# A change to a kernel

A Trainium2 kernel in raw Bass. Each change is traced through the code before it is run; then its result is given, and at the end why.

## The inputs

From the reference program:

~~~python
D_MODEL = 1024
BATCH = 1
SEQ = 512
DEPTH = 2
HEAD_DIM = 64
A_HEADS = 6
A_PATTERNS = ((128, 1), (512, 4), (2048, 16))
B_HEADS = 6
C_Q_HEADS = 6
C_KV_HEADS = 2
C_GROUP = C_Q_HEADS // C_KV_HEADS
C_WINDOW = 128
N_BRANCHES = 3
A_WIDTH = A_HEADS * HEAD_DIM
B_WIDTH = B_HEADS * HEAD_DIM
C_Q_WIDTH = C_Q_HEADS * HEAD_DIM
C_KV_WIDTH = C_KV_HEADS * HEAD_DIM
IN_SIZES = (A_WIDTH, A_WIDTH, A_WIDTH, B_WIDTH, B_WIDTH, B_WIDTH, B_HEADS,
            C_Q_WIDTH, C_KV_WIDTH, C_KV_WIDTH, N_BRANCHES * D_MODEL)
IN_COLS = sum(IN_SIZES)
BLOCK = 128
ROPE_THETA = 10000.0
RMS_EPS = 1e-6
NEG_INF = -1e30
PEER_HEADS = 8
PEER_DK = 256
PEER_DK_HALF = PEER_DK // 2
N_KEYS = 128
N_EXPERTS = N_KEYS * N_KEYS
PEER_TOPK = 16
PEER_CHUNK = 128
kernel_name = "hybrid_dilated_fox_swasink_peer"
_drawn_inputs = setup_inputs
def setup_inputs(seed: int = 0) -> dict:
    key = jax.random.key(seed)
    ks = jax.random.split(key, 18)
    f32 = jnp.float32
    def nrm(k, shape, scale):
        return jax.random.normal(k, shape, f32) * scale
    return {
        "x": nrm(ks[0], (BATCH, SEQ, D_MODEL), 1.0),
        "positions": jnp.broadcast_to(jnp.arange(SEQ, dtype=jnp.int32), (BATCH, SEQ)),
        "norm1_g": 1.0 + nrm(ks[1], (DEPTH, D_MODEL), 0.05),
        "w_in": nrm(ks[2], (DEPTH, D_MODEL, IN_COLS), D_MODEL ** -0.5),
        "b_forget": 2.0 + nrm(ks[3], (DEPTH, B_HEADS), 0.5),
        "sinks": nrm(ks[4], (DEPTH, C_Q_HEADS), 0.5),
        "b_gate": nrm(ks[5], (DEPTH, N_BRANCHES, D_MODEL), 0.1),
        "w_br_a": nrm(ks[6], (DEPTH, A_WIDTH, D_MODEL), A_WIDTH ** -0.5),
        "w_br_b": nrm(ks[7], (DEPTH, B_WIDTH, D_MODEL), B_WIDTH ** -0.5),
        "w_br_c": nrm(ks[8], (DEPTH, C_Q_WIDTH, D_MODEL), C_Q_WIDTH ** -0.5),
        "w_out": nrm(ks[9], (DEPTH, D_MODEL, D_MODEL), D_MODEL ** -0.5),
        "norm2_g": 1.0 + nrm(ks[10], (DEPTH, D_MODEL), 0.05),
        "peer_wq": nrm(ks[11], (DEPTH, D_MODEL, PEER_HEADS * PEER_DK), D_MODEL ** -0.5),
        "peer_k1": nrm(ks[12], (DEPTH, N_KEYS, PEER_DK_HALF), PEER_DK_HALF ** -0.5),
        "peer_k2": nrm(ks[13], (DEPTH, N_KEYS, PEER_DK_HALF), PEER_DK_HALF ** -0.5),
        "peer_u": nrm(ks[14], (DEPTH, N_EXPERTS, D_MODEL), D_MODEL ** -0.5),
        "peer_v": nrm(ks[15], (DEPTH, N_EXPERTS, D_MODEL), PEER_HEADS ** -0.5),
        "final_g": 1.0 + nrm(ks[16], (D_MODEL,), 0.05),
    }
def setup_inputs(seed=0):
    import zlib
    import numpy as np
    out = dict(_drawn_inputs(seed))
    spreads = {}
    factors = {'sinks': 5.131}
    for name, (base, spread) in spreads.items():
        noise = np.random.default_rng([zlib.crc32(name.encode()), seed]).standard_normal(out[name].shape)
        drawn = base * np.exp(spread * noise) if base else spread * noise
        out[name] = __import__('jax').numpy.asarray(drawn.astype(out[name].dtype))
    for name, factor in factors.items():
        out[name] = (out[name] * factor).astype(out[name].dtype)
    return out
~~~

## The kernel

This version passes the check below. Parts that the changes do not touch are left out, as marked.

~~~python
from contextlib import ExitStack
import numpy as np
import concourse.bass as bass
from concourse import mybir
ALU = mybir.AluOpType
ACT = mybir.ActivationFunctionType
F32 = mybir.dt.float32
F32R = mybir.dt.float32r
I32 = mybir.dt.int32
U32 = mybir.dt.uint32
AX = mybir.AxisListType
P = 128
T, D = 512, 1024
NT, NK = T // P, D // P
DH = 64
HEADS = 6
HP = HEADS // 2
TOPK = 16
PH = 8
RMS_EPS = 1e-6
SCALE = DH ** -0.5
MASKED = -1e30 / SCALE
CW = 2048
KV_CHUNKS, KV_COLS = 2, 4 * DH
KVW = NK // 2 * KV_COLS
PROJ_CHUNKS, PROJ_PARTS, PROJ_COLS = 4, 2, 454
F_COL, QA_COL, VA_COL = 0, 2 * HEADS, 2 * HEADS + 5 * P
OUT_PARTS = 2
EARLY, EARLY_CHUNKS = 4, 2
C_ATT, C_MRG, C_OUT, C_WQ, C_U, C_V = KV_CHUNKS + HP * PROJ_CHUNKS, NK * 3, 4, PH, 64, 64
# ... lines 31 to 33 left out
P_U = P_WQ + C_WQ // 2
P_V = P_U + C_U // 2
PAIRS = P_V + C_V // 2
# ... lines 37 to 39 left out
HB, F_BANK = (0, 1, 2, 4, 5, 6), 3
# ... lines 41 to 46 left out
TURN_BANK, O_BANK, GATE_BANK = 2, 3, 4
OUT_BANK = (2, 3, 0, 1), (4, 5, 6, 7)
PRE_SLOTS = 2
SLOTS = PRE_SLOTS + 2 * NW
FILLED = SLOTS - 1
PROJ_GROUPS = PROJ_CHUNKS * NT * NK // 2
EARLY_GROUPS, EARLY_FIRST, EARLY_LAST = EARLY * NK, 3, 5
SPLIT_HI_AT, SPLIT_LO_AT = {0: 0, 3: 1, 6: 2, 9: 3}, {1: 0, 4: 1, 7: 2, 10: 3}
LAST_HI_AT, LAST_LO_AT = {0: 0, 7: 1}, {1: 0, 8: 1}
# ... lines 56 to 64 stand in the diff
TD = NDT * P
ROWED = NT - 1
E = 32
TU = TD - E
# ... lines 69 to 99 stand in the diff
PI_BELOW = float(np.nextafter(np.float32(np.pi), np.float32(0)))
def wait_alone(eng, sem, value, passed):
    eng.wait_ge(sem, value)
    eng.sem_inc(passed, 1)
class Count:
    def __init__(self, sem):
        self.sem, self.n = sem, 0
# ... lines 107 to 110 left out
class Chain:
    def __init__(self, eng, sem, before, per, passed=None):
        self.eng, self.sem, self.before, self.per, self.n = eng, sem, before, per, 0
        self.passed = passed
    def __call__(self, ins):
        self.n += 1
        ins.then_inc(self.sem, 1)
        if self.passed:
            wait_alone(self.eng, self.sem, self.before + self.n, self.passed)
        else:
            self.eng.wait_ge(self.sem, self.before + self.n)
    def end(self):
        assert self.n == self.per, (self.n, self.per)
# ... lines 124 to 128 left out
def early_groups(i):
    if i <= PRE_SLOTS:
        return EARLY_FIRST * i
    spread = EARLY_GROUPS - EARLY_FIRST * PRE_SLOTS - EARLY_LAST
    return EARLY_GROUPS if i > SLOTS else EARLY_FIRST * PRE_SLOTS + spread * (i - PRE_SLOTS) // (SLOTS - PRE_SLOTS)
def merge_chunk(M):
    return EARLY_CHUNKS + M // 2 if M < EARLY else M
def blocks(br, qi):
# ... lines 137 to 143 stand in the diff
            return to.enter_context(nc.sbuf_tensor(name, shape, dt))
        def sem(name):
            return ctx.enter_context(nc.semaphore(name))
        ps = [ctx.enter_context(nc.psum_tensor(f"bank{i}", [P, T], F32)) for i in range(8)]
        h = sb("h", [P, NT, D])
        xT_hi, xT_lo = sb("xT_hi", [P, NK, T], F32R), sb("xT_lo", [P, NK, T], F32R)
        raw = [sb(f"raw{s}", [P, CW]) for s in range(2)]
# ... lines 151 to 156 stand in the diff
        final_g = raw[1][:, 0:D]
        bgate = sb("bgate_sb", [P, DEPTH, 3 * NK])
# ... lines 159 to 164 left out
        zero_r = sb("zero_r", [P, T], F32R)
# ... lines 166 to 174 left out
        kv = sb("kv", [P, NT, 4, 2, DH], to=heads)
# ... lines 176 to 186 left out
        acc, part = sb("acc", [P, T], to=merge), sb("part", [P, T], to=merge)
# ... lines 188 to 190 left out
        start = ExitStack()
        select_in = sb("select_in", [P, 2, P], to=start)
# ... lines 193 to 199 stand in the diff
        ids_e = sb("ids_e", [P, E], U32)
        act_e, g_e, w_e = sb("act_e", [P, E]), sb("g_e", [P, E]), sb("w_e", [P, E])
# ... lines 202 to 211 left out
        idx_t = sb("idx_t", [P, NT, 2, P], to=find)
        g_t, g_sum = sb("g_t", [P, NT, P], to=find), sb("g_sum", [P, NT * PH], to=find)
        find.close()
        table = ExitStack()
# ... lines 216 to 230 stand in the diff
        dve_passed, pool_passed, sp_passed, act_passed = (
            sem(n) for n in ("dve_passed", "pool_passed", "sp_passed", "act_passed"))
        raw_in = [sem(f"raw_in{s}") for s in range(2)]
        hi_done, lo_done, w_used = sem("hi_done"), sem("lo_done"), sem("w_used")
        hi0_done, lo0_done = sem("hi0_done"), sem("lo0_done")
        tables_link, tables_ready, angle_ready = sem("tables_link"), sem("tables_ready"), sem("angle_ready")
# ... lines 237 to 240 left out
        kv_ev, kv_link, v_copied, sink_link = sem("kv_ev"), sem("kv_link"), sem("v_copied"), sem("sink_link")
# ... lines 242 to 248 left out
        gate_ps, br_ps, sig_done, gated, acc_link, mg_hi_done, mg_lo_done, out_ps = (
            sem(n) for n in ("gate_ps", "br_ps", "sig_done", "gated", "acc_link", "mg_hi_done", "mg_lo_done", "out_ps"))
        q_ev, sc_ps, sc_ev = sem("q_ev"), sem("sc_ps"), sem("sc_ev")
        topk_link, look_link, shift_ready, exp_ready, idx_done, g_done, idx_ps, idx_ev = (
            sem(n) for n in ("topk_link", "look_link", "shift_ready", "exp_ready", "idx_done", "g_done", "idx_ps", "idx_ev"))
# ... lines 254 to 261 stand in the diff
        oh_done, g_ps, g_ev = sem("oh_done"), sem("g_ps"), sem("g_ev")
        gate_out = [sem(f"gate_out{s}") for s in range(2)]
        gate_ld = [sem(f"gate_ld{s}") for s in range(2)]
        act_ld = [sem(f"act_ld{s}") for s in range(2)]
        prod_done, w_hi_done, w_done, y_ps = (
            sem(n) for n in ("prod_done", "w_hi_done", "w_done", "y_ps"))
        final_in, out_ready, stored = sem("final_in"), sem("out_ready"), sem("stored")
# ... lines 269 to 275 stand in the diff
        block = ctx.enter_context(nc.Block())
        @block.sync
        def _(sp):
            for tt in X_TILES[0]:
                sp.dma_start(h[:, tt], a["x"][:, tt]).then_inc(x_in[tt], 16)
# ... lines 281 to 283 left out
            for l in range(DEPTH):
                lp, done = l * PAIRS, l * C_V
# ... lines 286 to 309 left out
                for s in range(KV_CHUNKS):
                    sp.wait_ge(lo_done, 2 * lp + s + 1)
# ... lines 312 to 318 stand in the diff
                    load_raw(lp + P_V - 5 + j // 2, j % 2)
                wait_alone(sp, g_ps, GROUPS * (l + 1) + G_RING, sp_passed)
# ... lines 321 to 341 left out
        def _(pool):
# ... lines 343 to 347 left out
            for l in range(DEPTH):
# ... lines 349 to 373 left out
                                           ALU.subtract).then_inc(lo_done if i else lo0_done, 1)
                wait_alone(pool, lo_done, 2 * (lp + P_U + J_G) + CR, pool_passed)
# ... lines 376 to 386 stand in the diff
        def _(act):
            def split_hi(p, s, n=CW):
                act.wait_ge(raw_in[s], 16 * p + 16)
                act.wait_ge(w_used, 2 * p + s + 1)
                act.activation(hi[s][:, 0:n], raw[s][:, 0:n], ACT.Copy).then_inc(hi_done, 1)
            def ahead(p, s, n=CW):
                split_hi(p + s, 1 - s, n)
            def tile(tt):
                return slice(tt * P, tt * P + P)
# ... lines 396 to 403 left out
            def squares(q):
                act.activation(rms[:, 0:1], eps[:], ACT.Sqrt)
                link = Chain(act, square_link, 2 * NT * q, 2 * NT)
# ... lines 407 to 417 left out
            for l in range(DEPTH):
# ... lines 419 to 449 left out
                for c in range(PROJ_CHUNKS):
                    p, s = lp + KV_CHUNKS // 2 + c // 2, c % 2
                    ahead(p, s)
                    if c == 3:
                        link = Chain(act, f_act, 2 * l, 2)
# ... lines 455 to 572 left out
                for st in range(FIND_STEPS):
                    if st + 1 not in HALVED:
                        ahead(lp + P_U + st // 2, st % 2)
                    if st == EXP_STEP:
                        act.wait_ge(shift_ready, l + 1)
                        act.dma_start(x_e[E_ROWS], a["norm_rows"][l, E_ROWS]).then_inc(norm_e_in, 16)
                        act.activation(g_t[:], g_t[:], ACT.Exp).then_inc(exp_ready, 1)
                    for i in range(2):
                        gelu(st // 2, st % 2, i)
                        if st + 2 in HALVED:
# ... lines 583 to 597 stand in the diff
                def store_gates(w):
                    act.wait_ge(g_ev, l * GROUPS + (w + 1) * PER_SLICE + G_RING)
                    act.dma_start(gate_d[w], gate_s[:, w % 2].rearrange("p i t -> p (i t)")).then_inc(gate_out[w % 2], 16)
                def onehots(q, n):
                    slot = q % G_RING
                    act.wait_ge(g_ps, l * GROUPS + q + 1)
                    for r in range(G_TOK):
                        t = q * G_TOK + r
                        last = act.activation(onehot[:, slot, r, 1], iota[:], ACT.Square, scale=-1.0, bias=idx2T[:, t:t + 1])
                    last.then_inc(oh_act_link, 1)
                    act.wait_ge(oh_act_link, n)
                    act.activation(onehot[:, slot, :, 1], onehot[:, slot, :, 1], ACT.Relu, scale=-1.0,
                                   bias=one[:, 0:1]).then_inc(oh_act_done, 1)
                for st in range(G_STEPS):
# ... lines 612 to 629 stand in the diff
                    act.wait_ge(w_used, 2 * (lp + P_V) + k + 1)
                    act.activation(w_hi[:, s], act_in[:, s], ACT.Copy).then_inc(w_hi_done, 1)
                with act.Fori(J_TAIL, C_U // 2) as j:
                    for s in range(2):
                        ahead(lp + P_U + j, s)
                        gelu(j, s, 0)
# ... lines 636 to 658 stand in the diff
            def split_lo(p, s, n=CW):
                dve.wait_ge(hi_done, 2 * p + s + 1)
                dve.tensor_tensor(lo[s][:, 0:n], raw[s][:, 0:n], hi[s][:, 0:n].bitcast(F32), ALU.subtract).then_inc(lo_done, 1)
            def ahead(p, s, n=CW):
                split_lo(p + s, 1 - s, n)
            dve.sem_inc(lo_done, CR)
# ... lines 665 to 669 left out
            def angles():
                link = Chain(dve, tables_link, 0, 12)
# ... lines 672 to 710 left out
            for l in range(DEPTH):
# ... lines 712 to 721 left out
                def rotate(link, rot, n, op):
                    ts = slice(op // 6 * 2, op // 6 * 2 + 2)
                    t1, t2 = rot[:, ts, :, 0], rot[:, ts, :, 1]
                    s_b, c_b = bc(sin[:, ts], 2, n), bc(cos[:, ts], 2, n)
                    t1s, t2s = (turned[:, i, 0:2 * n * 32].rearrange("p (t r d) -> p t r d", t=2, r=n) for i in range(2))
                    dst, a_, b_, how = ((t2s, t2, s_b, ALU.mult), (t1s, t1, s_b, ALU.mult), (t1, t1, c_b, ALU.mult),
                                        (t2, t2, c_b, ALU.mult), (t1, t1, t2s, ALU.subtract), (t2, t2, t1s, ALU.add))[op % 6]
                    link(dve.tensor_tensor(dst, a_, b_, how))
                for s in range(KV_CHUNKS):
# ... lines 731 to 743 stand in the diff
                for c in range(PROJ_CHUNKS):
                    if c == 3:
                        dve.wait_ge(f_ps, l + 1)
                        f_chain(dve.tensor_scalar(fg[:, 0], ps[F_BANK][0:F_ROWS, :], bforget[:, l:l + 1], None, ALU.add))
                        f_chain(dve.scalar_tensor_tensor(out=fg[:, 1], in0=fg[:, 0], scalar=-1.0, in1=fg[:, 0],
# ... lines 749 to 754 stand in the diff
                        rotate(link, rot, 6, op)
                link.end()
# ... lines 757 to 761 left out
                def attention(hp, last):
# ... lines 763 to 801 left out
                    for w in range(NW):
                        maxima(w)
                        at = LAST_LO_AT if last else SPLIT_LO_AT
# ... lines 805 to 849 left out
                for n in range(C_OUT):
                    s = n % 2
                    ahead(lp + P_OUT + n // 2, s)
                    for tt in range(NT if s else 0):
# ... lines 854 to 858 left out
                        hv = h[:, tt, r * T:(r + 1) * T]
# ... lines 860 to 863 left out
                                row_scale(2 * l + 1, tt - 1)
                row_scale(2 * l + 1, NT - 1)
# ... lines 866 to 872 stand in the diff
                    at = {}
                    for r in rows:
                        at[r] = found(dve.max(v(r)[:, 0:8], src(r)))
                    for r in rows:
                        dve.wait_ge(topk_link, at[r])
# ... lines 878 to 918 left out
                next_chunk = HALVED.stop
                def low_half():
                    if next_chunk == HALVED.stop:
                        wait_alone(dve, lo_done, 2 * (lp + P_U) + next_chunk + CR, dve_passed)
                    split_lo(lp + P_U + next_chunk // 2, next_chunk % 2)
                    return next_chunk + 1
                groups = lambda ap: ap.rearrange("p (x h k) -> p x h k", h=PH, k=TOPK)
                of_place = top_i[:].rearrange("p t x (h k) -> p (t x) h k", h=PH)
# ... lines 927 to 933 stand in the diff
                        dve.wait_ge(look_link, put.get(a - 2, looked.n))
                        at[a] = looked(dve.tensor_scalar(chosen[a % 2], slot_f, float(a), None, ALU.is_equal))
                    if a > 1:
# ... lines 937 to 943 stand in the diff
                looked(dve.tensor_reduce(g_sum[:], g_, AX.X, ALU.add))
                dve.wait_ge(look_link, looked.n)
                looked(dve.reciprocal(g_sum[:], g_sum[:]))
                for tt in range(NT):
                    dve.tensor_copy(idx_t[:, tt].rearrange("p x n -> p (x n)"), found_i[:, tt * 2 * P:(tt + 1) * 2 * P]).then_inc(idx_done, 1)
# ... lines 949 to 957 left out
                quarter = lambda kq: slice(kq * E, (kq + 1) * E)
# ... lines 959 to 965 left out
                dve.tensor_scalar(ids_e[:], w_e[:], P * P * l, None, ALU.add).then_inc(ids_done, 1)
                def extra_tokens():
                    dve.wait_ge(norm_e_in, 16 * (l + 1))
                    extra(dve.scalar_tensor_tensor(out=x_e[E_ROWS], in0=h[E_ROWS, E_TILE], scalar=rstd[E_ROWS, E_TILE:E_TILE + 1],
                                                   in1=x_e[E_ROWS], op0=ALU.mult, op1=ALU.mult))
                    for kq in range(KQ - 1):
# ... lines 972 to 994 stand in the diff
                for st in range(C_U - FIND_STEPS):
                    p, s = lp + P_U + J_G + st // 2, st % 2
# ... lines 997 to 1010 stand in the diff
                            dve.tensor_tensor(o[:, :, 1], bc(iota[:], 1, G_TOK), bc(idx2T[:, q * G_TOK:(q + 1) * G_TOK], 2, P),
                                              ALU.is_equal)
                        for r in range(G_TOK):
                            t = slice(q * G_TOK + r, q * G_TOK + r + 1)
                            last = dve.tensor_scalar(o[:, r, 0], iota[:], idx1T[:, t], gT[:, t], ALU.is_equal, ALU.mult)
                        last.then_inc(oh_done, 1)
# ... lines 1017 to 1023 stand in the diff
                    s, k, v = c % 2, l * C_V + c, l * V_LOADS + c // V_CHUNKS
# ... lines 1025 to 1029 left out
                    dve.tensor_tensor(a_, a_, g_in, ALU.mult).then_inc(prod_done, 1)
                    dve.wait_ge(w_hi_done, k + 1)
                    dve.tensor_tensor(w_lo[:, s], act_in[:, s], w_hi[:, s].bitcast(F32), ALU.subtract).then_inc(w_done, 1)
                weigh_step(0)
                assert n == U_ROW_OPS
# ... lines 1035 to 1044 stand in the diff
                assert n == ROW_OPS
                dve.wait_ge(row_done, ROW_OPS * (l + 1))
# ... lines 1047 to 1057 stand in the diff
        @block.tensor
        def _(pe):
            pe.sem_inc(w_used, CR)
            pe.sem_inc(sc_ps, CR)
            pe.sem_inc(idx_ps, 1)
# ... lines 1063 to 1066 left out
            def take(p, s):
                pe.wait_ge(lo_done, 2 * p + s + 1 + CR)
            def product(dst, a_, b_, first, last):
                pe.matmul(dst, a_[0], b_[0], start=first, stop=False)
                pe.matmul(dst, a_[0], b_[1], start=False, stop=False)
                return pe.matmul(dst, a_[1], b_[0], start=False, stop=last)
            def chunk(s, width, k):
                return [x[:, 0:k * width].rearrange("p (k c) -> p k c", k=k) for x in (hi[s], lo[s])]
            def at(pair, *ix):
                return [x[(slice(None), *ix)] for x in pair]
            xT = (xT_hi, xT_lo)
            def tile(tt):
                return slice(tt * P, tt * P + P)
# ... lines 1080 to 1093 left out
            with pe.Fori(0, DEPTH) as l:
# ... lines 1095 to 1236 left out
                for M in range(C_MRG):
# ... lines 1238 to 1241 left out
                    if M < EARLY:
                        w, first = chunk(s, P, 2 * HP), M % 2 * HP
                    else:
                        w, first = chunk(s, P, NK + HP), NK
# ... lines 1246 to 1300 left out
                def experts(j, s, i, first=0, end=NK, halved=None):
                    k = l * C_U + 2 * j + s
                    if first == 0:
                        if halved is not None and i == 0:
                            pe.wait_ge(lo0_done, len(HALVED) * l + halved - 1)
                        elif halved is not None or i == 0:
                            take(lp + P_U + j, s)
                        pe.wait_ge((gelu0, gelu1)[i], k + 1)
                    w = chunk(s, P, 2 * NK)
                    for kk in range(first, end):
                        last = product(ps[i][:, 0:TU], at(w, i * NK + kk), at(xT, kk, slice(0, TU)), kk == 0, kk == NK - 1)
                    if end == NK:
                        last.then_inc(w_used if i else u0_ps, 1)
                for st in range(FIND_STEPS):
                    for i in range(2):
                        experts(st // 2, st % 2, i, halved=st if st in HALVED else None)
# ... lines 1317 to 1326 stand in the diff
                        pe.wait_ge(oh_act_done, by_act)
                    pe.wait_ge(g_ev, q + 1)
                    for r in range(G_TOK):
# ... lines 1330 to 1385 stand in the diff
    dist = t + (T - P) - s
    count = ((dist >= 0) & (dist <= P)).astype(np.float64)
    for dil in (4, 16):
        count += (dist >= 0) & (dist % dil == 0)
    mask_a = np.where(count > 0, np.log(np.maximum(count, 1)) / SCALE, MASKED)
    mask_b = np.where(dist >= 0, 0.0, MASKED)
    d2 = t + P - np.arange(2 * P)[None, :]
    mask_c = np.where((d2 >= 0) & (d2 < P), 0.0, MASKED)
    select = np.zeros((P, 2, P))
# ... lines 1395 to 1402 stand in the diff
           peer_wq, peer_k1, peer_k2, peer_u, peer_v, final_g):
    depth = w_in.shape[0]
    A = HEADS * DH
    at, n = {}, 0
    for name, size in (("qa", A), ("ka", A), ("va", A), ("qb", A), ("kb", A), ("vb", A), ("f", HEADS),
                       ("qc", A), ("kc", 2 * DH), ("vc", 2 * DH), ("gate", 3 * D)):
        at[name] = n
# ... lines 1410 to 1412 left out
    for l in range(depth):
# ... lines 1414 to 1419 left out
        for hp in range(HP):
# ... lines 1421 to 1427 left out
            part = np.zeros((NK, P, PROJ_PARTS * PROJ_COLS), np.float32)
            first = F_COL if hp == 0 else QA_COL
            part[:, :, first:first + len(cols)] = w[:, :, cols]
            part = part.reshape(2, NK // 2, P, PROJ_PARTS, PROJ_COLS).transpose(3, 0, 2, 1, 4)
# ... lines 1432 to 1480 left out
~~~

## The check

Each version is built for the chip and then run in the instruction-level simulator with its race detector on. The run must end, and the outputs must be finite and agree with the reference within bounds. A version can fail by a data race, a semaphore race, a deadlock, NaN or inf, wrong values, a read of memory that it has not written, or a refusal by the build. The simulator fills memory that was never written with NaN and refuses most reads of bytes that still belong to an earlier tile. The race detector takes semaphore waits and drains, with what follows from them, as order. Queue order serves between TensorE's matmuls and transposes, except in the row-tile case below; on another engine it does not order a compute instruction's write after an earlier compute instruction's read, whatever the distance. It also counts as data races, when nothing orders them, two engines on one PSUM bank and 32-partition quadrant, reads included; two matmuls from different row tiles of one tiling mode into one bank and quadrant; and two Pool instructions in which different Q7 cores both read or both write the same 16 partitions, the cores being counted from each operand's start partition. A wait on an engine's compute instruction covers its earlier compute instructions. Most reads of SBUF or PSUM bytes last written under another tensor's name are refused, padding included.

## Change 1, to the kernel above

~~~diff
--- before.py
+++ after.py
@@ -56,9 +56,9 @@
 EVICT_AT = {4: [(0, 0), (0, 1)], 5: [(0, 2)], 6: [(0, 3)], 10: [(1, 0)], 11: [(1, 1)], 12: [(1, 2), (1, 3)]}
 ROPE_AT = (8, 9, 11)
 X_TILES = (3, 0, 1, 2), (0, 1, 2, 3)
-X_BANKS = ((6, 7, 0, 1), (2, 3), (4, 5), ()), ((0, 1, 2, 3, 4), (5,), (6,), (7,))
-FIND_STEPS = 16
-EXP_STEP, IDX_AT = 9, {14: (0,), 15: (1, 2)}
+X_BANKS = ((0, 1, 2, 3), (4, 5), (6, 7), ()), ((0, 1, 2, 3, 4), (5,), (6,), (7,))
+FIND_STEPS = 14
+EXP_STEP, IDX_AT = 7, {13: (0, 1, 2)}
 NEAR, FAR = 4, 4
 CANDS = NEAR * TOPK + (TOPK - NEAR) * FAR
 NDT = NT - 1
@@ -69,31 +69,34 @@
 KQ = P // E
 E_TILE, E_ROWS = NDT - 1, slice(P - E, P)
 G_RING, G_PER_STEP, G_TOK = 4, 3, 4
-GROUPS = TD // G_TOK
-G_STEPS = GROUPS // G_PER_STEP
+GROUPS = TU // G_TOK
+G_STEPS = -(-GROUPS // G_PER_STEP)
+G_SHORT = G_STEPS * G_PER_STEP - GROUPS
 J_G = FIND_STEPS // 2
 J_TAIL = J_G + G_STEPS // 2
 SLICE = 32
-SLICES = TD // SLICE
+SLICES = TU // SLICE
 PER_SLICE = SLICE // G_TOK
 V_LOADS, I_PER_LOAD = 16, 8
 V_CHUNKS = C_V // V_LOADS
 NR = 7
-ROW_OPS = E + 2 * P
-G_ROWS, TAIL_STEPS = 3, C_U - FIND_STEPS - G_STEPS
-ROWS_IN_G = G_ROWS * (G_STEPS - 1)
-FIRST_ROWS = 104
-U_ROW_OPS = E + FIRST_ROWS
-TAIL_ROWS = U_ROW_OPS - ROWS_IN_G
+ROW_OPS = 2 * (E + P)
+U_ROW_OPS = E + P
+ROWS_IN_G, TAIL_STEPS = 96, C_U - FIND_STEPS - G_STEPS
 V_ROW_OPS = ROW_OPS - U_ROW_OPS
 V_ROW_CHUNKS = C_V - 2
-E_GELU, E_WEIGH, E_TURN, E_COPY = 12, 14, 20, 24
+OH_PER_LAYER = 2 * G_STEPS - G_SHORT + 1
+V_BLOCKS = (2, 3, 4, 5, 6, 7, 0, 1)
+E_GELU, E_WEIGH = 12, 14
 OH_ACT = (1, 2)
 HALF = CW // 2
+def group(st, b):
+    return st * G_PER_STEP + b - G_SHORT
+def by_act(st, b):
+    return 2 * st + b - G_SHORT + 1
 HALVED = range(2, 10)
-LOOK_PER_CHUNK = 3
+LOW_HALF_AT = (4, 7, 10, 12)
 GATE_PARTS = 4
-FIRST_PAIR, REST_PAIR = 0, 8
 TWO_PI = 2 * np.pi
 ROUND = 1.5 * 2.0 ** 23
 PI_PARTS = (6.28125, 0.00193500518798828125, TWO_PI - 6.28125 - 0.00193500518798828125)
@@ -137,7 +140,7 @@
     return list(range(max(0, qi - 1) if br == 2 else 0, qi + 1))
 def build(nc, a, out):
     DEPTH = a["bgate"].shape[1]
-    act_d = nc.dram_tensor("act_d", (C_U, P, 2 * TD), F32, kind="Internal").ap()
+    act_d = nc.dram_tensor("act_d", (C_U, P, 2 * TU), F32, kind="Internal").ap()
     gate_d = nc.dram_tensor("gate_d", (SLICES, P, P * SLICE), F32, kind="Internal").ap()
     with ExitStack() as ctx:
         def sb(name, shape, dt=F32, to=ctx):
@@ -151,6 +154,7 @@
         hi = [sb(f"hi{s}", [P, CW], F32R) for s in range(2)]
         lo = [sb(f"lo{s}", [P, CW], F32R) for s in range(2)]
         ident, iota = sb("ident_sb", [P, P]), sb("iota_sb", [P, P])
+        spread = sb("spread_sb", [P, P])
         mask = {0: sb("mask_a", [P, T]), 1: sb("mask_b", [P, T]), 2: sb("mask_c", [P, 2 * P])}
         select = sb("select_sb", [P, 2, P], F32R)
         norm_g = sb("norm_g", [P, 2 * DEPTH, NK])
@@ -193,7 +197,7 @@
         start.close()
         idx1T, idx2T = sb("idx1T", [P, TD]), sb("idx2T", [P, TD])
         gT = sb("gT", [P, TD])
-        act_s = sb("act_s", [P, 2, 2, TD])
+        act_s = sb("act_s", [P, 2, 2, TU])
         x_row = sb("x_row", [P, D])
         ids = sb("ids", [P, P], U32)
         act_row, g_row, w_row = sb("act_row", [P, P]), sb("g_row", [P, P]), sb("w_row", [P, P])
@@ -216,15 +220,16 @@
         gate_s = sb("gate_s", [P, 2, P, SLICE], to=table)
         onehot = sb("onehot", [P, G_RING, G_TOK, 2, P], to=table)
         rows = sb("rows", [P, NR + 1, D], to=table)
-        x_e = rows[:, NR]
+        x_e = y_e = rows[:, NR]
         scores = rows[:].rearrange("p r d -> p (r d)").rearrange("p (h b t n) -> p h b t n", h=PH, b=2, t=NT)
         slot_f, found_i = rows[:, 0], rows[:, 1].bitcast(U32)
         chosen = [rows[:, 2], rows[:, 3]]
         table.close()
         weigh = ExitStack()
         gate_in = sb("gate_in", [P, 2, SLICES, I_PER_LOAD, SLICE], to=weigh)
-        w_lo, w_hi = sb("w_lo", [P, 2, 2, TD], F32R, weigh), sb("w_hi", [P, 2, 2, TD], F32R, weigh)
-        act_in = sb("act_in", [P, 2, 2, TD], to=weigh)
+        w_lo, w_hi = sb("w_lo", [P, 2, 2, TU], F32R, weigh), sb("w_hi", [P, 2, 2, TU], F32R, weigh)
+        act_in = sb("act_in", [P, 2, 2, TU], to=weigh)
+        yT = gate_in[:, 0].rearrange("p q i t -> p (q i t)").rearrange("p (k t) -> p k t", k=NK)
         weigh.close()
         first_in, ident_in, consts_in = sem("first_in"), sem("ident_in"), sem("consts_in")
         x_in = [sem(f"x_in{t}") for t in range(NT)]
@@ -254,8 +259,9 @@
         u0_ps, gelu0, gelu1 = sem("u0_ps"), sem("gelu0"), sem("gelu1")
         norm_in, x_row_done, ids_done, row_done = (sem(n) for n in ("norm_in", "x_row_done", "ids_done", "row_done"))
         row_gelu, row_weighed = sem("row_gelu"), sem("row_weighed")
-        norm_e_in, e_link, e_gelu, e_weighed, e_ps, e_turned = (
-            sem(n) for n in ("norm_e_in", "e_link", "e_gelu", "e_weighed", "e_ps", "e_turned"))
+        norm_e_in, e_link, e_gelu, e_weighed = (
+            sem(n) for n in ("norm_e_in", "e_link", "e_gelu", "e_weighed"))
+        v_ps, yT_act, yT_dve = sem("v_ps"), sem("yT_act"), sem("yT_dve")
         oh_act_link, oh_act_done = sem("oh_act_link"), sem("oh_act_done")
         rows_in = [sem(f"rows_in{r}") for r in range(NR)]
         act_out = [sem(f"act_out{s}") for s in range(2)]
@@ -269,7 +275,7 @@
         CR = 2
         first_loads = [(pos_i, a["pos"]), (sin, a["inv_freq"]), (select_in, a["select"])]
         ident_loads = [(ident, a["ident"]), (norm_g, a["norm_g"])]
-        loads = [(iota, a["iota"]), (mask[0], a["mask_a"]), (mask[1], a["mask_b"]), (mask[2], a["mask_c"]),
+        loads = [(iota, a["iota"]), (spread, a["spread"]), (mask[0], a["mask_a"]), (mask[1], a["mask_b"]), (mask[2], a["mask_c"]),
                  (bgate, a["bgate"]), (bforget, a["bforget"]), (sink, a["sink"]),
                  (keysT, a["keysT"])]
         CONSTS = 16 * len(loads)
@@ -312,7 +318,7 @@
                     sp.dma_start(raw[s][:, 0:KVW], a["stream"][2 * lp + s, :, 0:KVW]).then_inc(raw_in[s], 16)
                 load_weights(KV_CHUNKS // 2, P_V - 5)
                 for s in range(2):
-                    wait_alone(sp, gate_out[s], 16 * (SLICES // 2) * (l + 1), sp_passed)
+                    wait_alone(sp, gate_out[s], 16 * ((SLICES + 1 - s) // 2) * (l + 1), sp_passed)
                 wait_alone(sp, g_ev, GROUPS * (l + 1) + G_RING, sp_passed)
                 for j in range(2 * GATE_PARTS):
                     first_gates(j // GATE_PARTS, j % GATE_PARTS)
@@ -376,11 +382,11 @@
                 split_lo(lp + P_U + J_G, 0)
                 wait_alone(pool, ids_done, 2 * l + 2, pool_passed)
                 for n in range(ROW_OPS):
-                    N, k = ROW_OPS * l + n, (n - E) % P
+                    N, k = ROW_OPS * l + n, n % U_ROW_OPS
                     if N >= NR:
                         wait_alone(pool, row_done, N - NR + 1, pool_passed)
-                    which = ids_e[:, n:n + 1] if n < E else ids[:, k:k + 1]
-                    pool.indirect_dma_start(rows[:, N % NR], None, a["u_rows" if n < E + P else "v_rows"],
+                    which = ids_e[:, k:k + 1] if k < E else ids[:, k - E:k - E + 1]
+                    pool.indirect_dma_start(rows[:, N % NR], None, a["u_rows" if n < U_ROW_OPS else "v_rows"],
                                             bass.IndirectOffsetOnAxis(which, 0)
                                             ).then_inc(rows_in[N % NR], 16)
         @block.scalar
@@ -583,15 +589,15 @@
                             hi_half(st + 2, i)
                     for tt in IDX_AT.get(st, ()):
                         act.wait_ge(idx_ps, l * NDT + tt + 2)
-                        act.activation(idx1T[:, tile(tt)], ps[2 + tt % 2][:, 0:P], ACT.Copy)
-                        act.activation(idx2T[:, tile(tt)], ps[2 + tt % 2][:, P:2 * P], ACT.Copy)
-                        act.activation(gT[:, tile(tt)], ps[2 + tt % 2][:, 2 * P:3 * P], ACT.Copy).then_inc(idx_ev, 1)
+                        act.activation(idx1T[:, tile(tt)], ps[2 + tt][:, 0:P], ACT.Copy)
+                        act.activation(idx2T[:, tile(tt)], ps[2 + tt][:, P:2 * P], ACT.Copy)
+                        act.activation(gT[:, tile(tt)], ps[2 + tt][:, 2 * P:3 * P], ACT.Copy).then_inc(idx_ev, 1)
                     store_act(st // 2, st % 2)
                 def g_evac(q):
                     w, sl = q // PER_SLICE // 2, q // PER_SLICE % 2
                     act.wait_ge(g_ps, l * GROUPS + q + 1 + G_RING)
                     if q % PER_SLICE == 0 and not w == l == 0:
-                        act.wait_ge(gate_out[sl], 16 * (l * SLICES // 2 + w))
+                        act.wait_ge(gate_out[sl], 16 * (l * ((SLICES + 1 - sl) // 2) + w))
                     src = ps[4 + q % G_RING][:].rearrange("p (t i) -> p i t", t=G_TOK)
                     dst = gate_s[:, sl, :, q % PER_SLICE * G_TOK:(q % PER_SLICE + 1) * G_TOK]
                     act.activation(dst, src, ACT.Copy).then_inc(g_ev, 1)
@@ -612,18 +618,20 @@
                     j, s = J_G + st // 2, st % 2
                     ahead(lp + P_U + j, s)
                     for b in OH_ACT:
-                        onehots(st * G_PER_STEP + b, len(OH_ACT) * (G_STEPS * l + st) + b)
+                        if group(st, b) >= 0:
+                            onehots(group(st, b), OH_PER_LAYER * l + by_act(st, b))
                     if st == E_GELU:
                         act.wait_ge(row_done, ROW_OPS * l + E)
                         act.activation(w_e[:], act_e[:], ACT.Gelu).then_inc(e_gelu, 1)
                     for b in range(G_PER_STEP):
-                        q = st * G_PER_STEP + b
+                        q = group(st, b)
                         if b < 2:
                             gelu(j, s, b)
-                        g_evac(q)
+                        if q >= 0:
+                            g_evac(q)
                         if b == 1:
                             store_act(j, s)
-                        if q % PER_SLICE == PER_SLICE - 1:
+                        if q >= 0 and q % PER_SLICE == PER_SLICE - 1:
                             store_gates(q // PER_SLICE)
                 def weights_hi(k, s):
                     act.wait_ge(prod_done, l * C_V + k + 1)
@@ -636,23 +644,21 @@
                         gelu(j, s, 1)
                         store_act(j, s)
                 weights_hi(0, 0)
-                def gelu_rows(first, end):
-                    act.wait_ge(row_done, ROW_OPS * l + E + end)
-                    act.activation(w_row[:, first:end], act_row[:, first:end], ACT.Gelu).then_inc(row_gelu, 1)
+                act.wait_ge(row_done, ROW_OPS * l + U_ROW_OPS)
+                act.activation(w_row[:], act_row[:], ACT.Gelu).then_inc(row_gelu, 1)
                 def v_steps(j, last_pair=False):
                     for s in range(2):
                         if not (last_pair and s == 1):
                             ahead(lp + P_V + j, s)
                             weights_hi(2 * j + s + 1, 1 - s)
-                gelu_rows(0, FIRST_ROWS)
-                with act.Fori(0, REST_PAIR) as j:
-                    v_steps(j)
-                gelu_rows(FIRST_ROWS, P)
-                with act.Fori(REST_PAIR, C_V // 2 - 1) as j:
+                with act.Fori(0, C_V // 2 - 1) as j:
                     v_steps(j)
                 v_steps(C_V // 2 - 1, True)
                 if l + 1 < DEPTH:
                     split_hi(lp + PAIRS, 0, KVW)
+                for x in range(0, NK, 2):
+                    act.wait_ge(v_ps, NK * l + x + 1)
+                    act.activation(yT[:, V_BLOCKS[x]], ps[V_BLOCKS[x]][:, 0:TU], ACT.Copy).then_inc(yT_act, 1)
                 squares(2 * l + 2)
         @block.vector
         def _(dve):
@@ -731,13 +737,14 @@
                     ahead(lp, s, CW if s else KVW)
                 if l == 0:
                     angles()
-                dve.wait_ge(kv_ev, l + 1)
-                dve.wait_ge(tables_ready, 1)
-                link = Chain(dve, kv_link, 12 * l, 12, passed=dve_passed)
-                keys = kv[:, :, 0:2].rearrange("p t m c (x d) -> p t (m c) x d", x=2)
-                for op in range(12):
-                    rotate(link, keys, 4, op)
-                link.end()
+                def rotate_keys():
+                    dve.wait_ge(kv_ev, l + 1)
+                    dve.wait_ge(tables_ready, 1)
+                    turn = Chain(dve, kv_link, 12 * l, 12, passed=dve_passed)
+                    keys = kv[:, :, 0:2].rearrange("p t m c (x d) -> p t (m c) x d", x=2)
+                    for op in range(12):
+                        rotate(turn, keys, 4, op)
+                    turn.end()
                 rot = proj[:, :, QA_COL:QA_COL + 3 * P].rearrange("p t (r c d) -> p t r c d", r=6, c=2)
                 link = Chain(dve, rope_link, 12 * l * HP, 12)
                 f_chain = Chain(dve, f_link, 4 * l, 4)
@@ -749,6 +756,8 @@
                                                          op0=ALU.mult, op1=ALU.min))
                         dve.sem_inc(f_x, 1)
                     ahead(lp + KV_CHUNKS // 2 + c // 2, c % 2)
+                    if c == 0:
+                        rotate_keys()
                     if c == 2:
                         dve.wait_ge(proj_ev, 2 * NT * l * HP + NT)
                     for op in range(6 * (c - 2), 6 * (c - 1)) if c >= 2 else ():
@@ -866,7 +875,6 @@
                 x_split_lo(2 * l + 1)
                 dve.wait_ge(norm_in, 16 * (l + 1))
                 dve.wait_ge(xs_done, NT * (2 * l + 2))
-                dve.memset(act_s[:, :, :, TU:TD], 1.0)
                 dve.tensor_tensor(x_row[:], x_row[:], xs[:, ROWED], ALU.mult).then_inc(x_row_done, 1)
                 dve.wait_ge(x_row_done, l + 1)
                 def top16(rows, src, v, i, rest):
@@ -927,7 +935,6 @@
                 dve.wait_ge(look_link, looked.n)
                 looked(dve.tensor_copy(slot_f, slot_of[:].rearrange("p t x n -> p (t x n)")))
                 looked(dve.tensor_copy(groups(found_i), bc(of_place[:, :, :, 0], 3, TOPK)))
-                next_chunk = low_half()
                 at, put = {}, {}
                 for a in range(1, TOPK + 1):
                     if a < TOPK:
@@ -937,7 +944,7 @@
                         dve.wait_ge(look_link, put.get(a - 2, at[a - 1]))
                         put[a - 1] = looked(dve.copy_predicated(groups(found_i), groups(chosen[(a - 1) % 2].bitcast(U32)),
                                                                 bc(of_place[:, :, :, a - 1], 3, TOPK)))
-                    if a % LOOK_PER_CHUNK == 0 and next_chunk < FIND_STEPS:
+                    if a in LOW_HALF_AT:
                         next_chunk = low_half()
                 assert next_chunk == FIND_STEPS
                 dve.wait_ge(exp_ready, l + 1)
@@ -972,23 +979,31 @@
                         extra(dve.tensor_copy(x_e[quarter(kq)], x_e[E_ROWS]))
                     extra.end()
                 def row_op(n):
-                    N, k = ROW_OPS * l + n, slice((n - E) % P, (n - E) % P + 1)
+                    N, k = ROW_OPS * l + n, (n % U_ROW_OPS - E) % P
+                    k = slice(k, k + 1)
                     row = rows[:, N % NR]
                     dve.wait_ge(rows_in[N % NR], 16 * (N // NR + 1))
                     if n < E:
                         last = dve.tensor_tensor_reduce(row, row, x_e, 1.0, 0.0, ALU.mult, ALU.add, act_e[:, n:n + 1])
-                    elif n < E + P:
+                    elif n < U_ROW_OPS:
                         last = dve.tensor_tensor_reduce(row, row, x_row[:], 1.0, 0.0, ALU.mult, ALU.add, act_row[:, k])
+                    elif n < U_ROW_OPS + E:
+                        k = slice(n - U_ROW_OPS, n - U_ROW_OPS + 1)
+                        dve.wait_ge(row_done, ROW_OPS * l + n)
+                        if n == U_ROW_OPS:
+                            dve.wait_ge(e_weighed, l + 1)
+                            last = dve.tensor_scalar(y_e, row, w_e[:, k], None, ALU.mult)
+                        else:
+                            last = dve.scalar_tensor_tensor(out=y_e, in0=row, scalar=w_e[:, k], in1=y_e, op0=ALU.mult, op1=ALU.add)
                     else:
                         dve.wait_ge(row_done, ROW_OPS * l + n)
                         last = dve.scalar_tensor_tensor(out=h[:, ROWED], in0=row, scalar=w_row[:, k], in1=h[:, ROWED],
                                                         op0=ALU.mult, op1=ALU.add)
                     last.then_inc(row_done, 1)
-                def weigh_rows(part, first, end):
-                    dve.wait_ge(row_gelu, 2 * l + part + 1)
-                    dve.tensor_tensor(w_row[:, first:end], w_row[:, first:end], g_row[:, first:end],
-                                      ALU.mult).then_inc(row_weighed, 1)
-                    dve.wait_ge(row_weighed, 2 * l + part + 1)
+                def weigh_rows():
+                    dve.wait_ge(row_gelu, l + 1)
+                    dve.tensor_tensor(w_row[:], w_row[:], g_row[:], ALU.mult).then_inc(row_weighed, 1)
+                    dve.wait_ge(row_weighed, l + 1)
                 dve.wait_ge(lo_done, 2 * (lp + P_U + J_G) + 1 + CR)
                 wait_alone(dve, idx_ev, NDT * (l + 1) + 1, dve_passed)
                 n = 0
@@ -997,14 +1012,10 @@
                     if st == E_WEIGH:
                         dve.wait_ge(e_gelu, l + 1)
                         dve.tensor_tensor(w_e[:], w_e[:], g_e[:], ALU.mult).then_inc(e_weighed, 1)
-                    if st == E_COPY:
-                        dve.wait_ge(e_ps, l + 1)
-                        for kq in range(KQ):
-                            last = dve.tensor_copy(gT[quarter(kq), TU:TD], ps[2][0:E, quarter(kq)])
-                        last.then_inc(e_turned, 1)
-                        dve.wait_ge(e_turned, l + 1)
                     for b in range(G_PER_STEP if st < G_STEPS else 0):
-                        q = st * G_PER_STEP + b
+                        q = group(st, b)
+                        if q < 0:
+                            continue
                         o = onehot[:, q % G_RING]
                         dve.wait_ge(g_ps, l * GROUPS + q + 1)
                         if b not in OH_ACT:
@@ -1017,7 +1028,7 @@
                     ahead(p, s)
                     if st == 0:
                         extra_tokens()
-                    while n < (G_ROWS * st if st < G_STEPS else ROWS_IN_G + (st + 1 - G_STEPS) * TAIL_ROWS // TAIL_STEPS):
+                    while n < (st * ROWS_IN_G // (G_STEPS - 1) if st < G_STEPS else ROWS_IN_G + (st + 1 - G_STEPS) * (U_ROW_OPS - ROWS_IN_G) // TAIL_STEPS):
                         row_op(n)
                         n += 1
                 def weigh_step(c):
@@ -1035,10 +1046,8 @@
                 for c in range(C_V - 1):
                     ahead(lp + P_V + c // 2, c % 2)
                     weigh_step(c + 1)
-                    if c == 2 * FIRST_PAIR:
-                        weigh_rows(0, 0, FIRST_ROWS)
-                    if c == 2 * REST_PAIR:
-                        weigh_rows(1, FIRST_ROWS, P)
+                    if c == 2:
+                        weigh_rows()
                     while n < U_ROW_OPS + min(c + 1, V_ROW_CHUNKS) * V_ROW_OPS // V_ROW_CHUNKS:
                         row_op(n)
                         n += 1
@@ -1047,11 +1056,14 @@
                 dve.sem_inc(h_done, 1)
                 if l + 1 < DEPTH:
                     split_lo(lp + PAIRS, 0, KVW)
+                for x in range(1, NK, 2):
+                    dve.wait_ge(v_ps, NK * l + x + 1)
+                    dve.tensor_copy(yT[:, V_BLOCKS[x]], ps[V_BLOCKS[x]][:, 0:TU]).then_inc(yT_dve, 1)
                 for tt in range(NDT):
                     dve.wait_ge(y_ps, NDT * l + tt + 1)
                     for nh in range(2):
                         hv = h[:, tt, nh * T:(nh + 1) * T]
-                        last = dve.tensor_tensor(hv, hv, ps[2 * tt + nh][:], ALU.add)
+                        last = dve.tensor_tensor(hv, hv, ps[2 + 2 * tt + nh][:], ALU.add)
                     last.then_inc(h_done, 1)
                     row_scale(2 * l + 2, tt)
                 row_scale(2 * l + 2, NDT)
@@ -1317,10 +1329,10 @@
                     for tt in IDX_AT.get(st, ()):
                         pe.wait_ge(idx_done, l * NT + tt + 1)
                         pe.wait_ge(g_done, l + 1)
-                        pe.wait_ge(idx_ev, l * NDT + max(tt - 1, 0) + 1)
-                        pe.transpose(ps[2 + tt % 2][:, 0:P], idx_t[:, tt, 0], ident[:])
-                        pe.transpose(ps[2 + tt % 2][:, P:2 * P], idx_t[:, tt, 1], ident[:])
-                        pe.transpose(ps[2 + tt % 2][:, 2 * P:3 * P], g_t[:, tt], ident[:]).then_inc(idx_ps, 1)
+                        pe.wait_ge(idx_ev, l * NDT + 1)
+                        pe.transpose(ps[2 + tt][:, 0:P], idx_t[:, tt, 0], ident[:])
+                        pe.transpose(ps[2 + tt][:, P:2 * P], idx_t[:, tt, 1], ident[:])
+                        pe.transpose(ps[2 + tt][:, 2 * P:3 * P], g_t[:, tt], ident[:]).then_inc(idx_ps, 1)
                 def gates_of(q, slot, by_act):
                     pe.wait_ge(oh_done, q + 1)
                     if by_act is not None:
@@ -1330,56 +1342,70 @@
                         o = onehot[:, slot, r]
                         last = pe.matmul(ps[4 + slot][:, tile(r)], o[:, 1], o[:, 0], start=True, stop=True)
                     last.then_inc(g_ps, 1)
-                def g_steps(it):
-                    for st in range(G_RING):
-                        for i in range(2):
-                            experts(J_G + it * (G_RING // 2) + st // 2, st % 2, i)
-                            for b in range(i, 2 * i + 1):
-                                q = st * G_PER_STEP + b
-                                by_act = len(OH_ACT) * (l * G_STEPS + it * G_RING + st) + b if b in OH_ACT else None
-                                gates_of(l * GROUPS + it * (G_RING * G_PER_STEP) + q, q % G_RING, by_act)
-                with pe.Fori(0, E_TURN // G_RING) as it:
-                    g_steps(it)
-                pe.wait_ge(e_weighed, l + 1)
-                pe.wait_ge(idx_ev, NDT * (l + 1) + 1)
-                pe.transpose(ps[2][0:E, 0:P], w_e[:], ident[:]).then_inc(e_ps, 1)
-                with pe.Fori(E_TURN // G_RING, G_STEPS // G_RING) as it:
-                    g_steps(it)
+                def g_step(st, it=None):
+                    ahead = 0 if it is None else it * G_RING
+                    j, s = J_G + st // 2, st % 2
+                    for i in range(2):
+                        experts(j if it is None else j + it * (G_RING // 2), s, i)
+                        for b in range(i, 2 * i + 1):
+                            q = group(st, b)
+                            if q >= 0:
+                                from_act = OH_PER_LAYER * l + 2 * ahead + by_act(st, b) if b in OH_ACT else None
+                                gates_of(l * GROUPS + G_PER_STEP * ahead + q, q % G_RING, from_act)
+                g_step(0)
+                with pe.Fori(0, (G_STEPS - 1) // G_RING) as it:
+                    for st in range(1, G_RING + 1):
+                        g_step(st, it)
+                for st in range(1 + (G_STEPS - 1) // G_RING * G_RING, G_STEPS):
+                    g_step(st)
                 with pe.Fori(J_TAIL, C_U // 2) as j:
                     for s in range(2):
                         for i in range(2):
                             experts(j, s, i)
-                pe.wait_ge(gelu0, C_U * (l + 1) + 1)
-                pe.wait_ge(gelu1, C_U * (l + 1) + 1)
                 pe.wait_ge(g_ev, GROUPS * (l + 1) + G_RING)
-                pe.wait_ge(e_turned, l + 1)
-                for bank in range(2 * NDT):
-                    pe.matmul(ps[bank][:], zero_r[:, 0:P], zero_r[:], start=True, stop=False)
-                def weighted(s, tt):
-                    v = chunk(s, T, 4)
-                    for nh in range(2):
+                def weighted(s, first=False, last=False):
+                    v = chunk(s, P, 2 * NK)
+                    for x, d in enumerate(V_BLOCKS):
+                        if first and x >= NK - 2:
+                            pe.wait_ge((gelu0, gelu1)[d], C_U * (l + 1) + 1)
                         for i in range(2):
-                            for wp, vp in ((w_hi, 0), (w_hi, 1), (w_lo, 0)):
-                                last = pe.matmul(ps[2 * tt + nh][:], wp[:, s, i, tile(tt)], v[vp][:, 2 * i + nh],
-                                                 start=False, stop=False)
-                    return last
-                def v_steps(j, last_pair):
+                            done = product(ps[d][:, 0:TU], at(v, i * NK + d), at((w_hi, w_lo), s, i),
+                                           first and i == 0, last and i == 1)
+                        if last:
+                            done.then_inc(v_ps, 1)
+                    return done
+                def v_steps(j, first=False):
                     for s in range(2):
                         take(lp + P_V + j, s)
                         pe.wait_ge(w_done, l * C_V + 2 * j + s + 1 + CR)
-                        if not (last_pair and s == 1):
-                            for tt in range(NDT):
-                                last = weighted(s, tt)
-                            last.then_inc(w_used, 1)
-                with pe.Fori(0, C_V // 2 - 1) as j:
-                    v_steps(j, False)
-                v_steps(C_V // 2 - 1, True)
+                        weighted(s, first and s == 0).then_inc(w_used, 1)
+                v_steps(0, True)
+                with pe.Fori(1, C_V // 2 - 1) as j:
+                    v_steps(j)
+                for s in range(2):
+                    take(lp + P_V + C_V // 2 - 1, s)
+                    pe.wait_ge(w_done, l * C_V + C_V - 1 + s + CR)
+                    last = weighted(s, last=s == 1)
+                    if s == 0:
+                        last.then_inc(w_used, 1)
+                pe.wait_ge(v_ps, NK * (l + 1))
+                pe.sem_inc(w_used, 1)
+                pe.wait_ge(row_done, ROW_OPS * l + U_ROW_OPS + E)
+                pe.wait_ge(yT_act, NK // 2 * (l + 1) - 1)
+                pe.wait_ge(yT_dve, NK // 2 * (l + 1) - 1)
+                for nh in range(2):
+                    pe.matmul(ps[2 * NDT + nh][:], spread[:], y_e[:, nh * T:(nh + 1) * T], start=True, stop=True)
+                def turn_back(d, tt):
+                    n = min(TU - tt * P, P)
+                    return pe.transpose(ps[2 + 2 * tt + d // 4][0:n, tile(d % 4)], yT[:, d, tt * P:tt * P + n], ident[:])
+                for d in V_BLOCKS[:NK - 2]:
+                    for tt in range(NDT):
+                        turn_back(d, tt)
+                pe.wait_ge(yT_act, NK // 2 * (l + 1))
+                pe.wait_ge(yT_dve, NK // 2 * (l + 1))
                 for tt in range(NDT):
-                    last = weighted(1, tt)
-                    if tt == NDT - 1:
-                        last.then_inc(w_used, 1)
-                    for nh in range(2):
-                        last = pe.matmul(ps[2 * tt + nh][:], zero_r[:, 0:P], zero_r[:], start=False, stop=True)
+                    for d in V_BLOCKS[NK - 2:]:
+                        last = turn_back(d, tt)
                     last.then_inc(y_ps, 1)
 def constants():
     t, s = np.arange(P)[:, None], np.arange(T)[None, :]
@@ -1395,8 +1421,10 @@
     rows = 32 * np.arange(HP)
     for hh in range(2):
         select[rows + hh, hh] = select[rows + 2 + hh, hh] = -1.0 / SCALE
+    spread = np.zeros((P, P))
+    spread[np.arange(P), P - E + np.arange(P) % E] = 1.0
     freq = np.float32(10000.0) ** (-np.arange(0, DH, 2, dtype=np.float32) / np.float32(DH))
-    f = {"mask_a": mask_a, "mask_b": mask_b, "mask_c": mask_c, "select": select, "ident": np.eye(P),
+    f = {"mask_a": mask_a, "mask_b": mask_b, "mask_c": mask_c, "select": select, "ident": np.eye(P), "spread": spread,
          "iota": np.broadcast_to(np.arange(P), (P, P)), "inv_freq": np.broadcast_to(freq, (P, NT, DH // 2))}
     return {k: np.ascontiguousarray(v, dtype=np.float32) for k, v in f.items()}
 def layout(x, positions, norm1_g, w_in, b_forget, sinks, b_gate, w_br_a, w_br_b, w_br_c, w_out, norm2_g,
~~~

### Trace

1. Hunks in order.
- Constants: X_BANKS rotated; FIND_STEPS 14, EXP_STEP 7, IDX_AT {13: (0,1,2)}; GROUPS and SLICES from TU; G_SHORT, `group`, `by_act`, LOW_HALF_AT, V_BLOCKS, new row counts; E_TURN, FIRST_PAIR and others dropped.
- Storage: act_d, act_s, w_hi, w_lo, act_in shrink to TU; `spread` added; `y_e` aliases x_e; `yT` views gate_in slot 0.
- Semaphores: e_ps, e_turned out; v_ps, yT_act, yT_dve in.
- SP: gate_out counts. Pool: gathers for extra tokens also from v_rows.
- ACT: index evacuation from banks 2 to 4, group numbering, one row Gelu, yT copies.
- DVE: keys rotated after the c == 0 split, memset dropped, low_half schedule, y_e row operations, yT copies, sums from banks 2 to 7.
- PE: transposes to 2 + tt, g_step, V product with output [d, token], spread matmul, turn_back.
- Constants function: spread.

2. Numbers: TD = 384, TU = 352, GROUPS = 88, G_STEPS = 30, G_SHORT = 2, J_G = 7, J_TAIL = 22, SLICES = 11, ROW_OPS = 320, U_ROW_OPS = 160, TAIL_STEPS = 20, OH_PER_LAYER = 59. Step 0 yields group(0,2) = 0 only; step 29, b = 2 yields 87. by_act gives 1 at (0,2), 2 and 3 at step 1, 59 at (29,2). Counts match the constant.

3. PE loop: g_step(0), `Fori(0, 7)` with st 1 to 4, then st 29. At it = 6, st = 4: global step 28, j = 7 + 2 + 12 = 21, which is 7 + 28//2. Groups shift by 12 per trip, so `q % G_RING` holds; the ACT count shifts by 8, two per step. Layer 1 starts at group 88, also 0 modulo 4.

4. Gate slices: slot 0 gets 6 stores, slot 1 gets 5. `(SLICES + 1 - s) // 2` gives 6 and 5. g_evac for w = 1 in slot 0 waits for 16, the first store. The last store fires at q = 87, since 87 % 8 = 7. `first_gates` with GATE_PARTS = 4 is left out; if it cut slices in four, 11 would not divide. Its body is not printed, and 8 planes or 128 partitions would still divide.

5. Do index transposes collide with anything in bank 4? They wait for `idx_done` and `g_done`, which follow DVE's use of the scores, and `idx_ev >= l*NDT+1` requires the previous layer's copies. Gate group 0 then writes bank 4. Its `g_ev` wait does not cover the ACT copy, but DVE waits for `idx_ev` at `NDT*(l+1)+1` before making any one-hot, and PE waits for `oh_done`. The order is transitive.

6. low_half: 10 at the start, calls at a = 4, 7, 10, 12 split chunks 10 to 13, ending at 14. Pool takes chunk 14 after its wait, DVE starts at 15. ACT at step 7 waits for `shift_ready`; its increment lies in omitted lines, and the printed low_half calls all come later in the loop over a. x_e's DMA still follows that same wait.

7. Key rotation: could the new place deadlock? DVE now waits for hi of chunk 3 before rotating. ACT makes it at c = 0, needing its `raw_in` load and w_used for the KV chunks. A PE wait on kv_link before projection would not block that. An ACT wait on rotated keys before its c loop would, but ACT lines 419 to 449 are left out. The rotation is finished before proj rotation at c == 2, so `turned` is not shared in flight.

8. Row operations. At step 10 the bound is 960//29 = 33, so all 32 extra scores exist before ACT's step 12. At step 29 it is 96; at step 49 it is 160, matching the assert. V phase: c = 0 reaches 162, c = 61 reaches 320. w_row is first used at n = 192, far past c = 2 where weigh_rows runs. ACT's Gelu waits for 160 rows, which DVE finishes before weigh_step(0). No cycle.

9. y_e: at n = 160 DVE waits `row_done` 160 and `e_weighed`, then writes all 128 partitions; each later addition waits for the one before. It overwrites x_e, last read at n = 31. Pool picks ids_e[k] for k < 32 in both halves. ids_e is rewritten next layer after DVE has waited for every rows_in, so descriptor reads are over.

10. Memory. spread adds 512 bytes, act_s loses 512. Table set is 81920 bytes; rows begins at 49152 in it. Weigh set is 22528 + 3*5632 = 39424, so rows and y_e stay untouched. yT needs 8*352 = 2816 elements; gate_in[:, 0] holds 11*8*32 = 2816. It is the same tensor name.

11. V product. `chunk(s, P, 16)` block i*8+d is the same columns as before. Stationary is v [expert, 128], moving w [expert, 352], both F32R, output bank d, 352 columns in one bank. start is set only for chunk 0, i = 0, one group per bank, so the clearing rule in the Trainium skill's PSUM page does no harm. Banks 0 and 1 wait for gelu0/gelu1, 4 to 7 for g_ev, 2 and 3 were covered by idx_ev. w_done for the last pair: l*64 + 63 + s + 2, equal to the old formula at j = 31.

12. w_used: 63 increments from matmuls, then `sem_inc` after v_ps reaches 8(l+1). ACT's next KV split waits only for chunk 62, so ACT reaches its v_ps waits. No deadlock there.

13. yT: ACT copies banks 2, 4, 6, 0; DVE 3, 5, 7, 1. v_ps is raised per block in that order, so PE writes another bank meanwhile. v_ps follows w_done, hence DVE's gate_in reads are over. PE waits for 3 and 3 in layer 0, so banks 2 to 7 are free before spread and turn_back; banks 0 and 1 are read while PE writes elsewhere. Then 4 and 4 release d = 0 and 1.

14. Output: is the extra-token sum overwritten? The spread matmul fills banks 6 and 7; for tt = 2, n = 96, turn_back writes partitions 0:96 only. Rows 96 to 127 keep the four-quarter sum, as spread sends p to 96 + p%32. Per the PSUM page, clearing affects bits, not data. d//4 selects bank and d%4 column tile; DVE adds `ps[2+2*tt+nh]` in matching order, while PE is in later banks.

15. X_BANKS: outputs moved from 2tt to 2tt+2; mapping b to (b+2)%8 turns (6,7,0,1),(2,3),(4,5) into exactly the new tuple. The consumers are left out, but the release pattern is identical.

16. Weighing: no fault was found in printed lines. Riskiest new access is the turn_back transposes into banks holding V sums, closed by the `yT_act`/`yT_dve` waits of `NK // 2 * (l + 1) - 1`. Remaining doubt lies in first_gates, the ACT lines before projection, and unseen shapes of store_act and weigh_step. The forecast is a pass.

Verdict before the run: it passes the check (chance of passing: 75 in 100).

### Result

The version failed with a data race.

~~~text
RaceCondition: Single-core race (core 0)
READ(idx2T) without proper synchronization with prior op WRITE(idx2T) which is Activation instruction #430, but this READ is only synchronized with Activation instructions through #428.
Prior Instruction I-5299 : ACT Activation out=[dt.float32@idx2T_set:[[384, 128], [1, 128]]] in=[dt.float32@bank2_set+128:[[512, 128], [1, 128]], 0, 1, 0] func=ActivationFunctionType.Copy 
Current Instruction I-5317 : ACT Activation wait:S[g_ps]>=1 out=[dt.float32@onehot_set+128:[[4096, 128], [1, 128]]] in=[dt.float32@iota_sb_set:[[128, 128], [1, 128]], dt.float32@idx2T_set:[[384, 128], [1, 1]], -1, 0] func=ActivationFunctionType.Square 
~~~

## Trying a fix

Write I-5299 is ACT's copy of tile 0 into `idx2T` (#430); read I-5317 is ACT's first Square, for group 0 of layer 0. ACT is ordered only through #428. `g_ps>=1` is met by the ring credit of 4, so it orders no copy. Formerly PE waited for `idx_ev >= l*NDT + 2` before transposing tile 2, and ACT's wait on `idx_ps` brought tile 0's copies back as ordered. `pe.wait_ge(idx_ev, l * NDT + 1)` asks only for the previous layer's copies, so that path is gone. DVE's `idx_ev` wait does not help ACT's first groups. ACT needs its own wait for `NDT*(l+1)+1`, before its group loop: it covers all three tiles. Restoring PE's wait would serialise separate banks; `idx1T` and `gT` are read behind DVE's wait.

~~~diff
--- before.py
+++ after.py
@@ -615,4 +615,5 @@
                     act.activation(onehot[:, slot, :, 1], onehot[:, slot, :, 1], ACT.Relu, scale=-1.0,
                                    bias=one[:, 0:1]).then_inc(oh_act_done, 1)
+                act.wait_ge(idx_ev, NDT * (l + 1) + 1)
                 for st in range(G_STEPS):
                     j, s = J_G + st // 2, st % 2
~~~

The wait counts one credit and three copies per layer, all issued by ACT before it, so it cannot deadlock and no later increment can precede it. Every ACT read of `idx2T` then follows all copies. No space or semaphore is added. The main risk is a second fault hidden by the first, in the new V product, the `yT` copies or the left-out gate loads; the printed waits there appear complete. Chance of passing: 73 in 100.

The patched version passed the check.

The pass confirms that ACT lacked an order before group 0's reads, and the patch cures it; it was not run on a chip. "DVE's `idx_ev` wait does not help ACT's first groups" holds for group 0 alone: `g_evac(0)` orders the rest. "All issued by ACT" is not shown for the credit. Group 0 needs only `l * NDT + 2`. Placed after step 0's `ahead`, the wait would leave that split free.

## Why change 1 failed

The rule comes from the check: outside TensorE, a read needs a wait or drain that orders it after the earlier write, even when one engine issued both. Before the change, the round trip through PE's transpose of tile 2 supplied it for tile 0.

The Trainium skill's VectorE page gives measurements of stale same-engine scalar operands, a ScalarE one included, between consecutive instructions. At least seven activations lie between here, so harm on a chip is unclear (not run).

The trace in hindsight. Step 5 went wrong by omission. It noted that the transposes wait for `idx_ev >= l*NDT+1`, and closed with "The order is transitive". That holds for PE's gate matmul. ACT also reads `idx2T`, in `onehots`, and the chain through DVE and PE returns to ACT only at `g_evac(0)`, after the read. Step 2 had already found that step 0 yields only group 0 at b = 2, which belongs to `OH_ACT`, but it checked the count rather than the operands.

The waits for `q + 1` in `onehots` and `q + 1 + G_RING` in `g_evac` show that the first is met by the initial allowance. Step 16 therefore named the wrong riskiest access: the turn_back transposes are not what failed.

To carry over. When a change weakens a cross-engine wait, for instance because a buffer gained more banks, list every same-engine pair of accesses outside TensorE with a write among them that the old round trip also ordered, and check that it is still ordered by an explicit drain or by a remaining wait of that engine, at or before the later access, that is not met by an initial allowance.
